# A change to a kernel

A Trainium2 kernel in Tile. Each change is traced through the code before it is run; then its result is given, and at the end why.

## The inputs

From the reference program:

~~~python
D_MODEL = 1024
BATCH = 1
SEQ = 256
DEPTH = 2
D_FF = 2816
N_EVEN = (DEPTH + 1) // 2
N_ODD = DEPTH // 2
N_ADA = 9
EPS = 1e-6
NEG_INF = -1e30
Q_BLOCK = 128
CONV_WIDTH = 512
CONV_GROUPS = 8
CONV_TAPS = 3
MLA_HEADS = 8
MLA_NOPE = 64
MLA_ROPE = 32
MLA_V = 64
Q_LORA = 256
KV_LORA = 128
ROPE_THETA = 10000.0
HY_IN = 3 * CONV_WIDTH + Q_LORA + KV_LORA + MLA_ROPE
HY_MIX = CONV_WIDTH + MLA_HEADS * MLA_V
NSA_HEADS = 16
NSA_KV_HEADS = 2
NSA_GROUP = NSA_HEADS // NSA_KV_HEADS
NSA_DK = 64
CMP_BLOCK = 32
CMP_STRIDE = 16
CMP_HID = 128
SLC_BLOCK = 64
N_SEL = 8
WINDOW = 512
FORCE_SCORE = 1e4
NSA_KV_W = 2 * NSA_KV_HEADS * NSA_DK
NSA_IN = NSA_HEADS * NSA_DK + 3 * NSA_KV_W + 3 * NSA_HEADS
HEAD_DIM = 64
MEM_DIM = D_MODEL // 4
MEM_HEADS = MEM_DIM // HEAD_DIM
MEM_LEN = 256
FOX_DIM = D_MODEL - MEM_DIM
FOX_HEADS = FOX_DIM // HEAD_DIM
CONV_DIM = D_MODEL - MEM_DIM
CONV_WIDTH_2 = 31
D_FF_2 = ((8 * D_MODEL // 3 + 127) // 128) * 128
N_EXPERTS = 8
TOP_K = 2
DEPTH_3 = 1
def setup_inputs(seed=0):
    out = dict(first_inputs(seed))
    for name, value in second_inputs(seed + 1).items():
        if name != "x":
            out[name + "_2"] = value
    for name, value in third_inputs(seed + 2).items():
        if name != "x":
            out[name + "_3"] = value
    return out
def setup_inputs(seed=0):
    import zlib
    import numpy as np
    out = dict(_drawn_inputs(seed))
    spreads = {}
    factors = {'hy_q_norm': 7.921,
     'hy_kv_norm': 8.0,
     'nsa_cmp_pe': 3.291,
     'nsa_gate_b': 6.179,
     'norm_mix_2': 4.004,
     'norm_mem_2': 8.0,
     'g_mq_2': 8.0,
     'g_mk_2': 8.0,
     'fox_g_q_2': 5.473,
     'fox_g_k_2': 4.301,
     'conv_b_in_2': 5.188,
     'conv_ln_g_2': 2.843,
     'conv_ln_b_2': 3.45,
     'q_norm_g_3': 5.06,
     'k_norm_g_3': 4.608,
     'norm_xattn_g_3': 6.756,
     'norm_mem_g_3': 4.302,
     'xq_norm_g_3': 7.039,
     'xk_norm_g_3': 6.845,
     'conv_b_3': 36.603,
     'norm_ffn_g_3': 3.67}
    for name, (base, spread) in spreads.items():
        noise = np.random.default_rng([zlib.crc32(name.encode()), seed]).standard_normal(out[name].shape)
        drawn = base * np.exp(spread * noise) if base else spread * noise
        out[name] = __import__('jax').numpy.asarray(drawn.astype(out[name].dtype))
    for name, factor in factors.items():
        out[name] = (out[name] * factor).astype(out[name].dtype)
    return out
~~~

## The kernel

This version passes the check below. Parts that the changes do not touch are left out, as marked.

~~~python
import math
from contextlib import ExitStack
import numpy as np
import concourse.bass as bass
import concourse.tile as tile
from concourse import mybir
from concourse.bass import ds
from concourse.masks import make_identity
F32 = mybir.dt.float32
F32R = mybir.dt.float32r
BF = mybir.dt.bfloat16
I32 = mybir.dt.int32
AF = mybir.ActivationFunctionType
OP = mybir.AluOpType
AX = mybir.AxisListType
PSUM = bass.MemoryType.PSUM
P = 128
D = 1024
KD = D // P
S = 256
FF = 2816
# ... lines 22 to 26 left out
class Packed:
    def __init__(self, nc, shapes):
# ... lines 29 to 32 left out
        for key, (shape, dtype) in shapes.items():
            n = int(np.prod(shape))
            self.aps[key] = nc.dram_tensor(f"w_{key}", (n,), mybir.dt.from_np(np.dtype(dtype)),
# ... lines 36 to 44 left out
    def flat(self, key, off, ap):
        a = self.aps[key]
        return bass.AP(tensor=a.tensor, offset=a.offset + off, ap=ap)
# ... lines 48 to 81 left out
        cols.append((n, 8, lambda a, n=n: chunked(a[n + "_3"][0])))
# ... lines 83 to 132 left out
class Norm:
# ... lines 134 to 155 left out
        return bd.rsqrt(bd.small(1, tag="r"), v, 1)
    def scale(self, t, act=False):
# ... lines 158 to 165 left out
    def turn(self, t, halves=(0, 1)):
# ... lines 167 to 169 left out
        hs = []
        for i in halves:
# ... lines 172 to 175 left out
            hv = bd.tmp().rearrange("p (c q) -> p c q", q=P)
# ... lines 177 to 189 left out
        for c0, hv in hs:
# ... lines 191 to 195 left out
class Router(Norm):
# ... lines 197 to 200 left out
    def scale(self, t, act=False):
# ... lines 202 to 206 left out
    def turn(self, t):
        bd, nc = self.bd, self.bd.nc
        zt = []
        for c in range(0, KD, 4):
            p = bd.transposes(self.xn[t][:, c * P:], 4)
            z = bd.tmp().rearrange("p (c q) -> p c q", q=P)
            (nc.scalar.copy if c else nc.vector.tensor_copy)(z, p)
            zt += [z[:, k] for k in range(4)]
        lp = bd.ps()
        for k, z in enumerate(zt):
            bd.mm(lp[:, :8], z, self.wr[:, k], k == 0, k == KD - 1)
        lg, rank = self.lg[:, t], self.rank[:, t]
        nc.vector.tensor_copy(lg, lp[:, :8])
        a, b = (bd.tile(bd.rp, [P, 8, 8], n) for n in ("la", "lb"))
        mine, theirs = lg[:, :, None].to_broadcast([P, 8, 8]), lg[:, None, :].to_broadcast([P, 8, 8])
        nc.vector.tensor_tensor(b, theirs, mine, op=OP.is_equal)
        nc.vector.tensor_tensor(a, theirs, mine, op=OP.is_gt)
        nc.vector.tensor_tensor(b, b, self.lower, op=OP.mult)
        nc.vector.tensor_tensor(a, a, b, op=OP.add)
        nc.vector.tensor_reduce(rank, a, axis=AX.X, op=OP.add)
        nc.vector.tensor_scalar(self.mask[:, t], rank, 2.0, None, op0=OP.is_lt)
class Build:
    RAW, PART, SPLIT = 6, 1024, 4
    ON_DVE = (31, 31, 31, 4, 0, 0)
    def __init__(self, tc, pk, consts, out, stop=None, start=None, plan=None):
        self.tc, self.nc, self.pk, self.consts, self.result = tc, tc.nc, pk, consts, out
        self.stop, self.start = stop, start
        self.nid = 0
        self.plan, self.record = plan, []
        self.asked = self.loaded = self.cut = self.freed = 0
        self.raws, self.ready = {}, {}
# ... lines 238 to 244 stand in the diff
        self.wp = ctx.enter_context(tc.tile_pool(name="wp", bufs=self.SPLIT))
        self.tp = ctx.enter_context(tc.tile_pool(name="tp", bufs=4))
        self.sp = ctx.enter_context(tc.tile_pool(name="sp", bufs=2))
        self.hp = ctx.enter_context(tc.tile_pool(name="hp", bufs=1))
        self.pp = ctx.enter_context(tc.tile_pool(name="pp", bufs=8, space=PSUM))
    def name(self, s):
        self.nid += 1
        return f"{s}_{self.nid}"
    def const(self, shape, dt, n):
        return self.cp.tile(shape, dt, tag=n, name=n)
    def tmp(self, cols=512, dt=F32, tag="tmp", bufs=None):
        kw = {} if bufs is None else {"bufs": bufs}
        return self.tp.tile([P, cols], dt, tag=tag, name=self.name(tag), **kw)
    def small(self, cols=32, dt=F32, tag="sm", bufs=2):
        return self.sp.tile([P, cols], dt, tag=tag + str(cols), name=self.name(tag), bufs=bufs)
    def ps(self):
        return self.pp.tile([P, 512], F32, tag="ps", name=self.name("ps"))
    def tile(self, pool, shape, tag, bufs=1, dt=F32):
        return pool.tile(shape, dt, tag=tag, name=self.name(tag), bufs=bufs)
    def setup(self):
        nc = self.nc
        self.x = self.const([P, 2, D], F32, "x")
        self.ident = self.const([P, P], F32, "ident")
# ... lines 268 to 280 left out
        t = pool.tile(list(a.shape), F32, tag="tmp" if pool is self.tp else n, name=self.name(n))
        self.nc.gpsimd.dma_start(t, a)
        return t
    def load_row(self, key, off, n, pool, rows=P):
# ... lines 285 to 292 left out
        for n, w, _ in COLS[i]:
# ... lines 294 to 298 left out
    def defer(self, f, wait=0):
        self.pending.append((f, wait))
    def run_pending(self, last=False):
        fs, self.pending = self.pending, []
        for f, wait in fs:
            if wait and not last:
                self.pending.append((f, wait - 1))
            else:
                f()
    def feed(self, n=1):
        for _ in range(min(n, len(self.fill))):
# ... lines 310 to 314 left out
        for _ in range(min(n, len(self.bg))):
# ... lines 316 to 318 left out
    def fetch(self, item, c0, c1):
        key, gather, n, _ = item
        t = self.wp.tile([P, self.PART], F32, tag="raw", name=self.name("raw"), bufs=self.RAW)
        src = self.pk.take(key, P, c1 - c0, lambda a: gather(a).reshape(P, n)[:, c0:c1])
# ... lines 323 to 343 left out
    def wtile(self, key, idx, k0, k1, cols):
# ... lines 345 to 351 left out
        if self.plan is None:
# ... lines 353 to 368 left out
    def split(self, parts, n, w, pool=None):
        nc = self.nc
        pool = pool or self.wp
        h = pool.tile([P, 2048], F32R, tag="wh", name=self.name("wh"))
        l = pool.tile([P, 2048], F32R, tag="wl", name=self.name("wl"))
        o = 0
# ... lines 375 to 381 stand in the diff
        self.nc.tensor.matmul(out, lhsT, rhs, start=start, stop=stop)
    def token_gemm(self, ps, xs, w, first, last):
        wh, wl = w
        for k, (a, b) in enumerate(xs):
            self.mm(ps, a, wh[:, k], first and k == 0, False)
            self.mm(ps, a, wl[:, k], False, False)
            self.mm(ps, b, wh[:, k], False, last and k == len(xs) - 1)
    def chunks(self, xs, k0=0, k1=None):
        k1 = xs[0].shape[1] if k1 is None else k1
# ... lines 391 to 393 left out
    def gemm(self, xs, groups, skew=False, half=None):
        kc = len(xs)
        outs, tiles = [], []
        for key, idx, cols in groups:
            w = sum(c1 - c0 for c0, c1 in cols)
            step = min(kc, 2048 // w)
            ps = [self.ps()[:, :w] for _ in range(2)]
            outs.append(ps)
            for k0 in range(0, kc, step):
                tiles.append((ps, key, idx, k0, min(kc, k0 + step), cols))
        if skew:
# ... lines 405 to 411 stand in the diff
                    self.token_gemm(ps[u], self.of(xs, u, k0, k1), w, k0 == 0, k1 == kc)
                    self.feed()
                if i == len(tiles) - 1:
                    self.late += t == 1 or not skew
                elif not skew or t == 1:
                    self.free()
                if not skew and i == min(1, len(tiles) - 1):
                    self.run_pending()
            if half is not None:
                half(t, [ps[t] for ps in outs])
        return outs
    def channel_gemm(self, xs, key, idx, cols, outs):
        kc = len(xs)
        tiles = [(k0, k0 + 4, self.wtile(key, idx, k0, k0 + 4, cols)) for k0 in range(0, kc, 4)]
        for c, out in enumerate(outs):
            for k0, k1, (wh, wl) in tiles:
                for k in range(k0, k1):
                    h, l = xs[k]
                    a, b = wh[:, k - k0, c * P:(c + 1) * P], wl[:, k - k0, c * P:(c + 1) * P]
                    self.mm(out, a, h, k == 0, False)
                    self.mm(out, a, l, False, False)
                    self.mm(out, b, h, False, k == kc - 1)
# ... lines 434 to 437 left out
    def out_steps(self, xs, key, idx, norm=None, gate=None, held=3):
        kc = len(xs)
        tiles = [(k, min(k + 2, kc)) for k in range(0, kc, 2)]
        held = min(held, len(tiles))
        if norm is not None:
            norm = norm()
# ... lines 444 to 447 left out
        row = None
        def work(t, n, k0, k1, w):
            if acc[t] is None:
                acc[t] = [self.ps() for _ in range(2)]
            ws = tuple(v[:, :, n * 512:(n + 1) * 512] for v in w)
# ... lines 453 to 467 left out
        ws = []
# ... lines 469 to 499 left out
        for _ in self.out_steps(*args):
# ... lines 501 to 528 left out
        return self.rsqrt(self.small(1, tag="r"), v, 1)
# ... lines 530 to 532 left out
        self.nc.vector.tensor_tensor(l, src, h.bitcast(F32), op=OP.subtract)
    def pair(self, pool, shape, tag, bufs=1):
        return tuple(pool.tile(shape, F32R, tag=tag + x, name=self.name(tag + x), bufs=bufs) for x in "hl")
    def norm(self, a, b=None):
# ... lines 537 to 547 left out
        self.aux = []
# ... lines 549 to 554 left out
            t = pool.tile([P, D], F32, tag="aux", name=self.name("aux"), bufs=bufs)
# ... lines 556 to 585 left out
        r = self.tile(self.fp, [P, D], "row")
# ... lines 587 to 591 left out
        def spread():
            for n in range(2):
                p = self.ps()
                sl = slice(n * 512, (n + 1) * 512)
                self.mm(p, self.ones, r[:, sl], True, True)
                nc.scalar.activation(r[:, sl], p, AF.Copy, scale=factor)
            return r
        return spread
    def add_rows(self, t, n, ps, gate=None):
# ... lines 601 to 606 left out
        nc.vector.tensor_tensor(x, ps, x, op=OP.add)
    def ffn(self, ka, ia, a0, kb, ib, b0, kd, idn, norm=None, gate=None):
        nc, tc = self.nc, self.tc
        xs = self.chunks(self.hT)
# ... lines 611 to 631 left out
    def transposes(self, src, n, w=P, rows=P):
        p = self.ps()
        for c in range(n):
            self.nc.tensor.transpose(p[:w, c * rows:(c + 1) * rows], src[:, c * w:(c + 1) * w],
                                     self.ident[:rows, :rows])
        return p[:w, :n * rows].rearrange("p (c q) -> p c q", q=rows)
# ... lines 638 to 682 left out
        def turn(u, i):
            n = len(u["sub"]) * u["nk"] // P
            p = self.transposes(u["e"], n)
            et = self.tile(pool, [P, 512], "et", 3)
            u["et"] = et[:, :n * P].rearrange("p (c q) -> p c q", q=P)
            if i % 2:
                nc.scalar.copy(u["et"], p)
            else:
                nc.vector.tensor_copy(u["et"], p)
# ... lines 692 to 722 left out
        for _, f in late:
            f()
    def half_done(self, o, n, t, xs, c0):
        def done():
            self.turn_split(o, n, t, xs, c0)
            if t == 0 and self.out is not None:
                self.refill(self.out, 5)
        return done
    def attend_out(self, pool, jobs, xs, key, idx, norm=None, gate=None):
        self.out = self.out_steps(xs, key, idx, norm, gate, 4)
        self.attend(pool, jobs)
        for _ in self.out:
            pass
        self.out = None
    def spread(self, r, d):
        return r[:, :, None].to_broadcast([P, r.shape[1], d])
    def scaled_out(self, o, dv):
        def out(h0, h1, ps, r):
            self.nc.vector.tensor_tensor(o[:, h0 * dv:h1 * dv].rearrange("p (h d) -> p h d", d=dv), ps, self.spread(r, dv),
                                         op=OP.mult)
# ... lines 743 to 757 left out
        return self.rsqrt(self.small(m, tag="hr"), v, m)
# ... lines 759 to 793 left out
    def heads_T(self, dst, src, n, w, t):
        f = src.rearrange("p h d -> p (h d)")
        for h in range(0, n, 4):
            m = min(4, n - h)
            p = self.transposes(f[:, h * w:], m, w)
            d = dst[:w, h:h + m, t * P:(t + 1) * P]
            if (h // 4 + t) % 2:
                self.nc.vector.tensor_copy(d, p)
            else:
                self.nc.scalar.copy(d, p)
# ... lines 804 to 816 left out
        xs = self.chunks(hT)
# ... lines 818 to 841 left out
                def turn():
                    for t in range(2):
                        self.head_T(ys[t], 4, self.col(f"g_mk{i}"), kt.rearrange("p (j q) -> p j q", j=2), t)
                    nc.gpsimd.dma_start(k, kt)
# ... lines 846 to 853 left out
                def turn(t=t, y=y):
                    k = self.tmp()
                    self.cross_T(y, "xk_norm_g", k.rearrange("p (c q) -> p c q", c=4), 0, 0)
                    d = self.kept3[:, g * D:(g + 1) * D].rearrange("p (c q) -> p c q", c=4)
                    nc.gpsimd.dma_start(d[:, :, t * P:(t + 1) * P], k.rearrange("p (c q) -> p c q", c=4))
# ... lines 859 to 877 left out
    def refill(self, steps, n):
        self.fill += [lambda: next(steps, None)] * n
# ... lines 880 to 933 left out
    def memory_job(self, t, mq, mk, mv, o, done=None):
        row = lambda h: slice((h // 2) * 64, (h // 2) * 64 + 64)
        heads = [(mq[row(h), h % 2, t * P:(t + 1) * P], mk[row(h), h % 2], lambda b, h=h: mv[:, b, h * 64:(h + 1) * 64])
                 for h in range(4)]
# ... lines 938 to 944 left out
    def hybrid(self, norm):
        tc, nc = self.tc, self.nc
        xs = self.chunks(self.hT)
        with ExitStack() as ctx:
            outer = ctx.enter_context(tc.tile_pool(name=self.name("hy"), bufs=1))
            conv = self.pair(outer, [P, 4, S], "conv")
            qT = self.tile(outer, [96, 8, S], "qT")
            kT = self.tile(outer, [96, 8, S], "kT")
            v = self.tile(outer, [P, 2, 8, 64], "v")
            with tc.tile_pool(name=self.name("hyi"), bufs=1) as pool:
# ... lines 955 to 977 left out
                def turn():
                    for t in range(2):
                        p = self.transposes(cn[t], 3)
                        h = self.tmp()
                        for c in range(3):
                            g = self.col("hy_q_norm", c) if c < 2 else self.col("hy_kv_norm", 0)
                            nc.scalar.activation(h[:, c * P:(c + 1) * P], p[:, c], AF.Copy, scale=g)
                        sl = slice(t * P, (t + 1) * P)
                        self.store_split((cs[0][:, :, sl], cs[1][:, :, sl]),
                                         h[:, :384].rearrange("p (c q) -> p c q", q=P))
                self.defer(turn, 1)
                def conv_part(c):
                    a, b = self.ps(), self.ps()
                    u, gc, gb = a[:, :S], a[:, S:], b[:, :S]
# ... lines 992 to 1008 left out
                for t in range(2):
                    k = self.tile(pool, [P, 8, 96], "k", 2)
                    for i in range(2):
                        kv = kp[i][t].rearrange("p (h d) -> p h d", d=128)
# ... lines 1013 to 1016 left out
                qp = self.gemm(cq, [("hy_w_uq", 0, [(c, c + 384)]) for c in (0, 384)])
                for t in range(2):
                    q = self.tile(pool, [P, 8, 96], "q", 2)
                    for i in range(2):
                        nc.scalar.copy(q[:, 4 * i:4 * i + 4], qp[i][t].rearrange("p (h d) -> p h d", d=96))
                    self.rope(pool, q[:, :, 64:], q[:, :, 64:], cos[:, t], sin[:, t], 8, 16)
                    self.defer(lambda q=q, t=t: self.heads_T(qT, q, 8, 96, t), 1)
                conv_part(2)
                conv_part(3)
                self.run_pending(True)
            with tc.tile_pool(name=self.name("hya"), bufs=1) as pool:
                mix = self.pair(pool, [P, 4, S], "mix")
                jobs = []
                for t in range(2):
                    heads = [(qT[:, h, t * P:(t + 1) * P], kT[:, h], lambda b, h=h: v[:, b, h]) for h in range(8)]
                    o = self.tile(pool, [P, 512], "o")
                    jobs.append({"t": t, "heads": heads, "scale": 96 ** -0.5, "causal": True, "dv": 64, "guard": True,
                                 "out": self.scaled_out(o, 64), "done": self.half_done(o, 4, t, mix, 0)})
                self.attend_out(pool, jobs, self.chunks(conv) + self.chunks(mix), "hy_w_out", 0, norm,
                                lambda: self.ada_gate(0, 1, 1.0))
    def nsa(self, norm):
        tc, nc = self.tc, self.nc
        xs = self.chunks(self.hT)
# ... lines 1040 to 1084 stand in the diff
                    for g in range(2):
                        src = kvT[r, g]
                        win = bass.AP(tensor=kvT.tensor, offset=src.offset, ap=[src.ap[0], [1, 32], [16, 15]])
# ... lines 1088 to 1125 stand in the diff
                                nc.vector.tensor_tensor(o[:, h0:h1], ps, self.spread(r, 64), op=OP.mult)
                                if h0 == 0:
                                    more[t] = self.compressed(pool, t, qh, kc, vc, unseen, g3, o)
                                next(more[t], None)
                                return
                            y = self.tmp()
                            yv = y.rearrange("p (h d) -> p h d", d=64)
                            nc.vector.tensor_tensor(yv, ps, self.spread(r, 64), op=OP.mult)
                            nc.vector.tensor_tensor(o[:, h0:h1], o[:, h0:h1], yv, op=OP.add)
                            if h0 == 0:
                                next(more[t], None)
# ... lines 1137 to 1142 stand in the diff
        last, self.aux_last = self.aux_last, 0
        while self.aux:
            self.background()
        self.aux_last = last
        return [self.compress_weight(b) for b in range(3)]
    def compress_weight(self, b):
        w = self.fp.tile([P, D], F32, tag="aux", name=self.name("cw"), bufs=3)
# ... lines 1150 to 1156 stand in the diff
            w = ws[b] if b < 3 else self.compress_weight(b)
            for l in range(8):
# ... lines 1159 to 1172 stand in the diff
        bc = lambda m, n: m[:, None, t * 15:(t + 1) * 15].to_broadcast([P, n, 15])
# ... lines 1174 to 1180 stand in the diff
        nc.vector.tensor_reduce(mx, e, axis=AX.X, op=OP.max)
        nc.vector.tensor_scalar(mx, mx, 0.1 * NEG, None, op0=OP.max)
        nc.vector.tensor_tensor(e, e, self.spread(mx, 15), op=OP.subtract)
        nc.scalar.activation(e, e, AF.Exp, scale=0.125)
        r = self.small(16, tag="rc")
        nc.vector.tensor_reduce(r, e, axis=AX.X, op=OP.add)
        nc.vector.tensor_scalar(r, r, 1e-20, None, op0=OP.max)
        nc.vector.reciprocal(r, r)
        nc.vector.tensor_tensor(r, r, g3[:, :, 0], op=OP.mult)
        yield
        et = self.tmp()[:120, :2 * P].rearrange("p (g q) -> p g q", q=P)
        nc.scalar.copy(et, self.transposes(e.rearrange("p h n -> p (h n)"), 2, 120))
        yield
        for g in range(2):
            p = self.ps()
            self.mm(p, et[:, g], vc[g].rearrange("p r d -> p (r d)"), True, True)
            y = self.tmp()
            yv = y.rearrange("p (h d) -> p h d", d=64)
            nc.vector.tensor_tensor(yv, p.rearrange("p (h d) -> p h d", d=64), self.spread(r[:, g * 8:(g + 1) * 8], 64),
                                    op=OP.mult)
            nc.vector.tensor_tensor(o[:, g * 8:(g + 1) * 8], o[:, g * 8:(g + 1) * 8], yv, op=OP.add)
    def fox(self, norm):
        tc, nc = self.tc, self.nc
        xs = self.chunks(self.hT)
        with ExitStack() as ctx:
            outer = ctx.enter_context(tc.tile_pool(name=self.name("fx"), bufs=1))
            qT = self.tile(outer, [66, 12, S], "qT")
            kT = self.tile(outer, [66, 12, S], "kT")
# ... lines 1209 to 1211 left out
            with tc.tile_pool(name=self.name("fxi"), bufs=1) as pool:
# ... lines 1213 to 1220 left out
                p, = self.gemm(xs, [("fox_w_in_2", 0, [(2304, 2572)])], True)
                for t in range(2):
                    f, n, e = (self.small(12, tag=x) for x in ("lfa", "lfb", "lfc"))
                    nc.vector.tensor_tensor(f, p[t][:, :12], bf, op=OP.add)
                    nc.vector.scalar_tensor_tensor(n, f, -1.0, f, op0=OP.mult, op1=OP.min)
                    nc.scalar.activation(e, n, AF.Exp)
# ... lines 1227 to 1238 left out
                for w, dst, g in ((768, kT, gk), (0, qT, gq)):
                    ps = self.gemm(xs, [("fox_w_in_2", 0, [(w + o, w + o + 384)]) for o in (0, 384)])
                    for t in range(2):
                        y = self.tile(pool, [P, 12, 66], "y", 2)
                        vs = self.small(12, tag="fv")
# ... lines 1244 to 1253 left out
                        one, own = (64, 65) if w == 0 else (65, 64)
                        nc.vector.memset(y[:, :, one], 1.0)
                        nc.vector.tensor_scalar(y[:, :, own], cs[:, t], 1.0 if w == 0 else -1.0, None, op0=OP.mult)
                        def turn(y=y, dst=dst, g=g, t=t):
                            f = y.rearrange("p h d -> p (h d)")
                            for h in range(0, 12, 4):
                                tr = self.transposes(f[:, h * 66:], 4, 66)
                                d = dst[:, h:h + 4, t * P:(t + 1) * P]
                                if h == 4:
                                    nc.vector.tensor_scalar(d, tr, g, None, op0=OP.mult)
                                else:
                                    nc.scalar.activation(d, tr, AF.Copy, scale=g)
# ... lines 1266 to 1273 left out
            with tc.tile_pool(name=self.name("fxa"), bufs=1) as pool:
                mix = self.pair(pool, [P, KD, S], "mix")
                jobs = []
                for t in range(2):
                    o = self.tile(pool, [P, D], "o")
                    jobs.append(self.memory_job(t, mq, mk, mv, o[:, 768:]))
                    heads = [(qT[:, h, t * P:(t + 1) * P], kT[:, h], lambda b, h=h: v[:, b, h]) for h in range(12)]
# ... lines 1281 to 1286 left out
    def conformer(self, norm):
        tc, nc = self.tc, self.nc
        xs = self.chunks(self.hT)
        with ExitStack() as ctx:
            outer = ctx.enter_context(tc.tile_pool(name=self.name("cf"), bufs=1))
# ... lines 1292 to 1341 left out
            with tc.tile_pool(name=self.name("cfi"), bufs=1) as pool:
# ... lines 1343 to 1347 left out
                def turn():
                    b = [self.ps() for _ in range(2)]
                    for t in range(2):
                        for i in range(4):
                            o = (i // 2) * S + t * P
                            nc.tensor.transpose(b[i % 2][:, o:o + P], ys[t][:, i * P:(i + 1) * P], self.ident)
                    for c in range(2):
                        glu(4 + c, b[c][:, :S], b[c][:, S:])
                    for t in range(2):
                        self.head_T(ms[t], 4, self.col("g_mq1"), mq, t)
                    self.refill(self.attend_steps(pool, jobs), 10)
# ... lines 1359 to 1383 left out
            with tc.tile_pool(name=self.name("cfn"), bufs=1) as pool:
# ... lines 1385 to 1389 left out
                for h in halves:
                    nc.vector.scalar_tensor_tensor(cv[:, h], mu[:, None, :].to_broadcast([P, 3, S]), -1.0 / 768, cv[:, h],
# ... lines 1392 to 1395 left out
                for t in range(2):
                    for c in range(6):
                        self.mm(ss[:, t:t + 1], sq[:, c, t * P:(t + 1) * P], self.ones[:, :1], c == 0, c == 5)
                v = self.small(2, tag="lnv")
                nc.vector.tensor_scalar(v, ss[:, :2], 1.0 / 768, EPS, op0=OP.mult, op1=OP.add)
                r = self.rsqrt(self.small(2, tag="lnr"), v, 2)
                dg = self.tmp()[:, :S]
                nc.vector.tensor_tensor(dg.rearrange("p (t q) -> p t q", t=2), self.ident[:, None, :].to_broadcast([P, 2, P]),
                                        r[:, :, None].to_broadcast([P, 2, P]), op=OP.mult)
                self.feed(2)
                rb = self.ps()[:, :S]
                self.mm(rb, self.ones, dg, True, True)
                for c in range(0, 6, 2):
                    h = slice(c, c + 2)
                    nc.vector.tensor_tensor(cv[:, h], cv[:, h], rb[:, None, :].to_broadcast([P, 2, S]), op=OP.mult)
                    for k in range(c, c + 2):
                        nc.scalar.activation(cv[:, k], cv[:, k], AF.Silu, scale=self.col("conv_ln_g", k),
# ... lines 1413 to 1419 stand in the diff
        self.nc.gpsimd.dma_start(wr, self.pk.take("moe_router_2", P, 64, lambda a: a[0].reshape(KD, P, 8).transpose(1, 0, 2)))
        lower = self.tile(self.rp, [P, 64], "lower")
        self.nc.gpsimd.dma_start(lower, self.consts["lower"])
        self.rt = Router(self, [self.x[:, t] for t in range(2)], g, wr, lower)
        return self.rt
    def route(self, outer):
        tc, nc = self.tc, self.nc
        rt = self.rt
        zs = self.pair(outer, [P, 2, D], "z")
# ... lines 1429 to 1431 left out
        with tc.tile_pool(name=self.name("rt"), bufs=1) as pool:
# ... lines 1433 to 1435 left out
            self.run_pending()
            self.feed(1)
            p = self.ps()
            self.mm(p[:, 0:8], before, mask[:, 0], True, True)
            self.mm(p[:, 8:16], self.ones, mask[:, 0], True, False)
            self.mm(p[:, 8:16], before, mask[:, 1], False, True)
            self.mm(p[:, 16:24], self.ones, mask[:, 0], True, False)
# ... lines 1443 to 1463 left out
    def gather(self, pool, zs, slot, pos, mask, gate, n, bufs=2):
# ... lines 1465 to 1469 left out
        of = oh.bitcast(F32)
# ... lines 1471 to 1494 left out
        steps = [hot] + [lambda k=k: chunk(k) for k in range(KD)] + [back]
        return (xt, sg, ot), steps
    def experts(self, pool, todo, hooks=None):
# ... lines 1498 to 1500 left out
        def up(e, j):
            xs, _, _, weights = todo[e]
# ... lines 1503 to 1514 left out
            hs = self.pair(pool, [P, 4, P], "aT", 2)
            acts[e, j] = hs
            def turn():
                self.store_split(hs, self.transposes(g, 4))
            self.defer(turn)
        def down(e, j):
# ... lines 1521 to 1523 left out
            hs = self.chunks(acts.pop((e, j)))
# ... lines 1525 to 1530 left out
            if j == 6:
                _, sg, ot, _ = todo[e]
# ... lines 1533 to 1551 left out
        self.run_pending()
    def moe(self):
        tc, nc = self.tc, self.nc
        with ExitStack() as ctx:
            outer = ctx.enter_context(tc.tile_pool(name=self.name("moe"), bufs=1))
            slot = self.load("slot", outer)
            zs, mask, gate, pos, most = self.route(outer)
            with tc.tile_pool(name=self.name("moi"), bufs=1) as pool:
                todo, hooks = [], {}
                def prepare(e0):
                    es = (e0, e0 + 1)
                    (xt, sg, ot), steps = self.gather(pool, zs, slot, *([a[:, :, e] for e in es] for a in (pos, mask, gate)), 2)
                    for i, e in enumerate(es):
                        def weights(kind, j, b, e=e):
                            if kind == "down":
                                k = 4 * j + 2 * b
                                return self.wtile("moe_w_down_2", (0, e), k, k + 2, [(0, D)])
                            return self.wtile(f"moe_w_{kind}_2", (0, e), 4 * b, 4 * b + 4, [(512 * j, 512 * j + 512)])
                        sl = slice(i * P, (i + 1) * P)
                        todo[e] = ([(xt[:, k, 0, sl], xt[:, k, 1, sl]) for k in range(KD)], sg[:, i:i + 1], ot[:, i], weights)
                    return steps
                todo = [None] * 8
# ... lines 1574 to 1580 stand in the diff
                    def first(e0=e0):
                        steps = prepare(e0)
                        steps[0]()
                        for j, part in ((2, steps[1:3]), (3, steps[3:5]), (4, steps[5:7]), (5, steps[7:])):
                            hooks[e0 - 1, j] = part
# ... lines 1586 to 1588 left out
    def crowded(self, outer, slot, zs, mask, gate, pos, most):
        tc, nc = self.tc, self.nc
        n = nc.values_load(most[0:1, 0:1], min_val=0, max_val=S)
        size = 3584 * D
        with tc.If(n > P):
            with tc.For_i(0, 8, 1) as e, tc.tile_pool(name=self.name("mox"), bufs=1) as pool:
# ... lines 1595 to 1597 left out
                nc.vector.tensor_scalar(cols[0], cols[0], float(P), None, op0=OP.subtract)
                (xt, sg, ot), steps = self.gather(pool, zs, slot, [cols[0]], [cols[1]], [cols[2]], 1, 1)
                for f in steps:
# ... lines 1601 to 1627 left out
                ys.append(self.tile(pool, [P, 512], "py", 2))
# ... lines 1629 to 1641 left out
    def third_mix(self, norm):
        tc, nc = self.tc, self.nc
        xs = self.chunks(self.hT)
        with ExitStack() as ctx:
            outer = ctx.enter_context(tc.tile_pool(name=self.name("tm"), bufs=1))
            mix = self.pair(outer, [P, KD, S], "mix")
            qT = self.tile(outer, [P, 4, S], "qT")
            kT = self.tile(outer, [P, 4, S], "kT")
            v = self.tile(outer, [P, 2, 512], "v")
            with tc.tile_pool(name=self.name("tmi"), bufs=1) as pool:
# ... lines 1652 to 1662 left out
                def half(t, ps):
                    r = self.head_rstd(ps, 8, 64)
                    for i, dst in enumerate((qT, kT)):
                        y, a, b = (self.tile(pool, [P, 8, 64], n, 2) for n in ("ry", "ra", "rb"))
                        rk = r[:, 8 * i:8 * i + 8].rearrange("p (i j) -> p i j", i=2)
                        nc.vector.tensor_tensor(y.rearrange("p (j i) d -> p i j d", i=2),
                                                ps[i].rearrange("p (i j d) -> p i j d", i=2, d=64),
                                                rk[:, :, :, None].to_broadcast([P, 2, 4, 64]), op=OP.mult)
                        wide = lambda w: w[:, None, t].to_broadcast([P, 8, 64])
                        nc.vector.tensor_tensor(a, y, wide(tabs[2 * i]), op=OP.mult)
                        nc.vector.tensor_tensor(b, y, wide(tabs[2 * i + 1]), op=OP.mult)
                        z = self.tile(pool, [P, 8, 64], "z", 4)
                        nc.vector.tensor_tensor(z[:, :, :32], a[:, :, :32], b[:, :, 32:], op=OP.subtract)
                        nc.vector.tensor_tensor(z[:, :, 32:], a[:, :, 32:], b[:, :, :32], op=OP.add)
                        def turn(z=z, dst=dst):
                            nc.scalar.copy(dst[:, :, t * P:(t + 1) * P], self.transposes(z.rearrange("p h d -> p (h d)"), 4))
                        self.defer(turn, t)
# ... lines 1680 to 1698 left out
    def cross(self, norm):
        tc, nc = self.tc, self.nc
        xs = self.chunks(self.hT)
        with ExitStack() as ctx:
            outer = ctx.enter_context(tc.tile_pool(name=self.name("xa"), bufs=1))
            qT = self.tile(outer, [P, KD, S], "qT")
            kT = self.tile(outer, [P, KD, S], "kT")
# ... lines 1706 to 1708 left out
            def half(t, ps):
                for i, y in enumerate(self.cross_norm(ps)):
                    def turn(i=i, y=y):
                        self.cross_T(y, "xq_norm_g", qT, 4 * i, t)
                    if t:
                        self.fill.append(turn)
                    else:
                        self.defer(turn)
# ... lines 1717 to 1731 left out
        xs = self.chunks(self.hT)
# ... lines 1733 to 1755 left out
                def turn(j=j, ys=ys):
                    ps = [self.ps() for _ in range(2)]
                    for t in range(2):
                        for i in range(4):
                            o = (i % 2) * S + t * P
                            nc.tensor.transpose(ps[i // 2][:, o:o + P], ys[t][:, i * P:(i + 1) * P], self.ident)
                    finish(j, ps)
# ... lines 1763 to 1779 left out
        for half in range(2):
# ... lines 1781 to 1821 left out
        self.done = False
# ... lines 1823 to 1843 left out
            with tc.tile_pool(name="fp", bufs=1) as self.fp:
# ... lines 1845 to 1877 left out
    pk = Packed(nc, shapes)
# ... lines 1879 to 1904 left out
~~~

## The check

Each version is built for the chip and then run in the instruction-level simulator with its race detector on. The run must end, and the outputs must be finite and agree with the reference within bounds. A version can fail by a data race, a semaphore race, a deadlock, NaN or inf, wrong values, a read of memory that it has not written, or a refusal by the build. The simulator fills memory that was never written with NaN and refuses most reads of bytes that still belong to an earlier tile. Tile gives a tile its slot at its first write; tiles of one tag take their slots in the order in which the code first writes them, while other ready work may be reordered; a deadlock over slots is found when the kernel is built. The race detector takes semaphore waits and drains, with what follows from them, as order. Queue order serves between TensorE's matmuls and transposes, except in the row-tile case below; on another engine it does not order a compute instruction's write after an earlier compute instruction's read, whatever the distance. It also counts as data races, when nothing orders them, two engines on one PSUM bank and 32-partition quadrant, reads included; two matmuls from different row tiles of one tiling mode into one bank and quadrant; and two Pool instructions in which different Q7 cores both read or both write the same 16 partitions, the cores being counted from each operand's start partition. A wait on an engine's compute instruction covers its earlier compute instructions. Most reads of SBUF or PSUM bytes last written under another tensor's name are refused, padding included.

## Change 1, to the kernel above

~~~diff
--- before.py
+++ after.py
@@ -238,7 +238,7 @@
         self.bg, self.pending, self.fill = [], [], []
         self.owed = self.rate = self.late = 0
         self.out = self.early = None
-        self.hold = False
+        self.on_pool = False
     def pools(self, ctx):
         tc = self.tc
         self.cp = ctx.enter_context(tc.tile_pool(name="cp", bufs=1))
@@ -375,7 +375,7 @@
         for t in parts:
             c = slice(o, o + t.shape[1])
             nc.scalar.copy(h[:, c], t)
-            (nc.gpsimd if self.hold else nc.vector).tensor_tensor(l[:, c], t, h[:, c].bitcast(F32), op=OP.subtract)
+            (nc.gpsimd if self.on_pool else nc.vector).tensor_tensor(l[:, c], t, h[:, c].bitcast(F32), op=OP.subtract)
             o = c.stop
         return (h[:, :n].rearrange("p (k w) -> p k w", w=w), l[:, :n].rearrange("p (k w) -> p k w", w=w))
     def mm(self, out, lhsT, rhs, start, stop):
@@ -405,7 +405,7 @@
             ws = [self.wtile(key, idx, k0, k1, cols) for _, key, idx, k0, k1, cols in tiles]
         for t in range(2 if skew else 1):
             for i, (ps, key, idx, k0, k1, cols) in enumerate(tiles):
-                if skew and t == 0 and i == len(tiles) - 1:
+                if skew and i == len(tiles) - 1:
                     self.run_pending()
                 w = ws[i] if skew else self.wtile(key, idx, k0, k1, cols)
                 for u in ([t] if skew else range(2)):
@@ -1040,45 +1040,48 @@
         with ExitStack() as ctx:
             outer = ctx.enter_context(tc.tile_pool(name=self.name("ns"), bufs=1))
             qT = self.tile(outer, [P, 8, S], "qT")
-            kT = self.tile(outer, [P, 2, S], "kT")
+            kT = self.tile(outer, [P, 2, 2, S], "kT")
             kv = self.tile(outer, [P, 2, 512], "kv")
             gs = self.tile(outer, [P, 2, 48], "gs")
             kc = self.tile(outer, [P, 32], "kc")
             vc = [self.tile(outer, [120, 8, 64], f"vc{g}") for g in range(2)]
             own, unseen = (self.load(n, outer) for n in ("own", "unseen"))
+            w2 = self.tile(outer, [P, 3, 64], "w2")
+            for i, j in enumerate((0, 0, 1)):
+                nc.gpsimd.dma_start(w2[:, i], self.pk.flat("nsa_cmp_w2", j * P * 64, [[64, P], [1, 64]]))
             with tc.tile_pool(name=self.name("nsi"), bufs=1) as pool:
                 kvT = self.tile(pool, [P, 2, S], "kvT")
                 gb = self.load_row("nsa_gate_b", 0, 48, pool)
-                w2 = self.tile(pool, [P, 3, 64], "w2")
-                for i, j in enumerate((0, 0, 1)):
-                    nc.gpsimd.dma_start(w2[:, i], self.pk.flat("nsa_cmp_w2", j * P * 64, [[64, P], [1, 64]]))
                 cw = self.compress_weights()
                 blk = self.tile(pool, [P, 32, 2, 2, 15], "blk")
                 nc.gpsimd.memset(blk, 0.0)
-                pc, pk = self.gemm(xs, [("nsa_w_in", 0, [(1024, 1536)]), ("nsa_w_in", 0, [(1536, 1840)])], True)
-                for t in range(2):
+                def keys(j, t, src):
+                    y = self.tile(pool, [P, 2, P], "ks", 4)
+                    nc.scalar.copy(y[:, 0], src)
+                    for g in range(2):
+                        nc.vector.tensor_copy(y[:, 1, g * 64:(g + 1) * 64], src[:, (1 - g) * 64:(2 - g) * 64])
+                    def turn():
+                        nc.vector.tensor_copy(kT[:, j, :, t * P:(t + 1) * P],
+                                              self.transposes(y.rearrange("p i d -> p (i d)"), 2))
+                    return turn
+                def queries(c, t, src):
+                    y = self.tile(pool, [P, 4, P], "q", 4)
+                    (nc.scalar.copy if t else nc.vector.tensor_copy)(y, src.rearrange("p (h d) -> p h d", d=P))
+                    return lambda: self.heads_T(qT[:, 4 * c:4 * c + 4], y, 4, P, t)
+                def half(t, ps):
+                    pc, pq = ps
                     kvc = self.tile(pool, [P, 2, P], "kvc", 2)
                     nc.scalar.copy(kvc.rearrange("p g (j d) -> p g j d", d=64),
-                                   pc[t][:, :256].rearrange("p (j g d) -> p g j d", j=2, g=2))
-                    nc.vector.tensor_copy(kv[:, t, :256], pc[t][:, 256:])
-                    nc.scalar.copy(kv[:, t, 256:], pk[t][:, :256])
-                    z = self.small(48, tag="gz")
-                    nc.vector.tensor_tensor(z, pk[t][:, 256:], gb, op=OP.add)
-                    nc.scalar.activation(z, z, AF.Exp, scale=-1.0)
-                    nc.vector.tensor_scalar(z, z, 1.0, None, op0=OP.add)
-                    nc.vector.reciprocal(gs[:, t], z)
-                    def turn(t=t, kvc=kvc):
-                        self.heads_T(kvT, kvc, 2, P, t)
-                        p = self.ps()
-                        for j in range(2):
-                            nc.tensor.transpose(p[:, j * P:(j + 1) * P], kv[:, t, j * 256:j * 256 + P], self.ident)
-                        nc.vector.tensor_copy(kT[:, :, t * P:(t + 1) * P], p[:, :256].rearrange("p (j q) -> p j q", q=P))
-                    self.defer(turn)
+                                   pc[:, :256].rearrange("p (j g d) -> p g j d", j=2, g=2))
+                    turns = [lambda: self.heads_T(kvT, kvc, 2, P, t), keys(0, t, pc[:, 256:384]), queries(0, t, pq)]
+                    nc.scalar.copy(kv[:, t, :P], pc[:, 384:])
+                    for f in turns:
+                        self.defer(f)
+                self.gemm(xs, [("nsa_w_in", 0, [(1024, 1536)]), ("nsa_w_in", 0, [(0, 512)])], True, half)
                 mem = self.memory_rows("mem_2")
-                pq, = self.gemm(xs, [("nsa_w_in", 0, [(0, 512)])])
-                qs = [self.tile(pool, [P, 8, 2, 64], "q", 2) for _ in range(2)]
-                for t in range(2):
-                    (nc.scalar.copy if t else nc.vector.tensor_copy)(qs[t][:, :, 0], pq[t].rearrange("p (r d) -> p r d", d=64))
+                pq, = self.gemm(xs, [("nsa_w_in", 0, [(512, 1024)])])
+                for t in range(2):
+                    self.defer(queries(1, t, pq[t]))
                 pe = self.col("cmp_pe")
                 for j in range(2):
                     r = slice(64 * j, 64 * j + 64)
@@ -1088,38 +1091,34 @@
                         nc.vector.tensor_tensor(blk[r, :, j, g], win, pe[r, :, None].to_broadcast([64, 32, 15]), op=OP.add)
                 for t in range(2):
                     mem.all(t)
-                steps = self.compress(pool, cw, blk)
+                steps = self.compress(cw, blk, w2, kc, vc, own)
                 self.refill(steps, 4)
-                pq, = self.gemm(xs, [("nsa_w_in", 0, [(512, 1024)])])
+                pk, = self.gemm(xs, [("nsa_w_in", 0, [(1536, 1840)])])
                 self.drain()
-                hs = next(steps)
-                for t in range(2):
-                    (nc.scalar.copy if t else nc.vector.tensor_copy)(qs[t][:, :, 1], pq[t].rearrange("p (r d) -> p r d", d=64))
-                for t in range(2):
-                    self.heads_T(qT, qs[t].rearrange("p r g d -> p r (g d)"), 8, P, t)
-                p = self.ps()
-                self.mm(p[:, :30], w2[:, 0:2].rearrange("p i d -> p (i d)"), hs[:, 0], True, True)
-                nc.vector.tensor_copy(kc[:, :30], p[:, :30])
-                for g in range(2):
-                    rep = self.tile(pool, [P, 8, 15], "rep")
-                    nc.vector.tensor_copy(rep, hs[:, 1, None, g * 15:(g + 1) * 15].to_broadcast([P, 8, 15]))
-                    p = self.ps()
-                    self.mm(p[:120, :64], rep.rearrange("p r n -> p (r n)"), w2[:, 2], True, True)
-                    vs = self.tile(pool, [P, 64], "vs")
-                    nc.scalar.copy(vs[:120], p[:120, :64])
-                    nc.vector.tensor_tensor(vc[g], vs[:120, None, :].to_broadcast([120, 8, 64]),
-                                            own[:120, :, None].to_broadcast([120, 8, 64]), op=OP.mult)
+                self.run_pending()
+                turns = []
+                for t in range(2):
+                    turns.append(keys(1, t, pk[t][:, :P]))
+                    nc.scalar.copy(kv[:, t, P:256], pk[t][:, P:256])
+                    z = self.small(48, tag="gz")
+                    nc.vector.tensor_tensor(z, pk[t][:, 256:], gb, op=OP.add)
+                    nc.scalar.activation(z, z, AF.Exp, scale=-1.0)
+                    nc.vector.tensor_scalar(z, z, 1.0, None, op0=OP.add)
+                    nc.vector.reciprocal(gs[:, t], z)
+                for f in turns:
+                    f()
             with tc.tile_pool(name=self.name("nsa"), bufs=1) as pool:
                 mix = self.pair(pool, [P, KD, S], "mix")
                 jobs, more = [], {}
                 for t in range(2):
                     ts = slice(t * P, (t + 1) * P)
-                    o = self.tile(pool, [P, 16, 64], "o")
+                    o = self.fp.tile([P, D], F32, tag="aux", name=self.name("o"), bufs=3).rearrange("p (h d) -> p h d", d=64)
                     g3 = gs[:, t].rearrange("p (h j) -> p h j", j=3)
-                    qh = [qT[(h // 8) * 64:(h // 8) * 64 + 64, h % 8, ts] for h in range(16)]
+                    rows = [slice((h % 2) * 64, (h % 2) * 64 + 64) for h in range(16)]
+                    qh = [qT[rows[h], h // 2, ts] for h in range(16)]
                     for j in range(2):
-                        heads = [(qh[h], kT[(h // 8) * 64:(h // 8) * 64 + 64, j],
-                                  lambda b, h=h, j=j: kv[:, b, j * 256 + 128 + (h // 8) * 64:][:, :64]) for h in range(16)]
+                        heads = [(qh[h], kT[rows[h], j, (h // 8 + h) % 2],
+                                  lambda b, h=h, j=j: kv[:, b, j * P + (h // 8) * 64:][:, :64]) for h in range(16)]
                         def out(h0, h1, ps, r, j=j, o=o, g3=g3, t=t, qh=qh):
                             nc.vector.tensor_tensor(r, r, g3[:, h0:h1, 1 + j], op=OP.mult)
                             if j == 0:
@@ -1137,6 +1136,7 @@
                         done = self.half_done(o.rearrange("p h d -> p (h d)"), 8, t, mix, 0) if j else None
                         jobs.append({"t": t, "heads": heads, "scale": 0.125, "causal": True, "dv": 64, "guard": True,
                                      "out": out, "done": done})
+                self.refill(steps, 3)
                 self.refill(self.memory_2(mem), 19)
                 self.attend_out(pool, jobs, self.chunks(mix), "nsa_w_out", 0, norm, lambda: self.ada_gate(1, 1, 1.0))
     def compress_weights(self):
@@ -1150,7 +1150,7 @@
         self.nc.gpsimd.dma_start(w, self.pk.take("nsa_cmp_w1", P, D, lambda a: np.concatenate(
             [a[0, j].reshape(32, 64, P)[b * 8:(b + 1) * 8].transpose(1, 0, 2) for j in range(2)], 0)))
         return w
-    def compress(self, pool, ws, blk):
+    def compress(self, ws, blk, w2, kc, vc, own):
         nc = self.nc
         hid = self.ps()[:, :60]
         for b in range(4):
@@ -1159,14 +1159,24 @@
                 self.mm(hid, w[:, l * P:(l + 1) * P], blk[:, b * 8 + l].rearrange("p j g n -> p (j g n)"),
                         b == 0 and l == 0, b == 3 and l == 7)
             yield
-        hs = self.tile(pool, [P, 2, 30], "hs")
-        hv = hs.rearrange("p j n -> p (j n)")
-        e = self.tile(pool, [P, 60], "ce")
+        hs, e = (self.tmp()[:, :60] for _ in range(2))
         nc.scalar.activation(e, hid, AF.Exp, scale=-1.0)
         nc.vector.tensor_scalar(e, e, 1.0, None, op0=OP.add)
         nc.vector.reciprocal(e, e)
-        nc.vector.tensor_tensor(hv, hid, e, op=OP.mult)
-        yield hs
+        nc.vector.tensor_tensor(hs, hid, e, op=OP.mult)
+        rep = self.tmp()[:, :240].rearrange("p (g r n) -> p g r n", g=2, r=8)
+        nc.vector.tensor_copy(rep, hs[:, 30:].rearrange("p (g n) -> p g n", g=2)[:, :, None, :].to_broadcast([P, 2, 8, 15]))
+        yield
+        p = self.ps()
+        self.mm(p[:, :30], w2[:, 0:2].rearrange("p i d -> p (i d)"), hs[:, :30], True, True)
+        nc.vector.tensor_copy(kc[:, :30], p[:, :30])
+        for g in range(2):
+            p = self.ps()
+            self.mm(p[:120, :64], rep[:, g].rearrange("p r n -> p (r n)"), w2[:, 2], True, True)
+            vs = self.tmp()[:, :64]
+            nc.scalar.copy(vs[:120], p[:120, :64])
+            nc.vector.tensor_tensor(vc[g], vs[:120, None, :].to_broadcast([120, 8, 64]),
+                                    own[:120, :, None].to_broadcast([120, 8, 64]), op=OP.mult)
     def compressed(self, pool, t, qh, kc, vc, unseen, g3, o):
         nc = self.nc
         e = self.tile(pool, [P, 16, 15], "ec")
@@ -1174,7 +1184,7 @@
         for g in range(2):
             s = self.ps()
             for h in range(8):
-                self.mm(s[:, h * 15:(h + 1) * 15], qh[g * 8 + h], kc[g * 64:(g + 1) * 64, g * 15:(g + 1) * 15], True, True)
+                self.mm(s[:, h * 15:(h + 1) * 15], qh[g * 8 + h], kc[(h % 2) * 64:(h % 2) * 64 + 64, g * 15:(g + 1) * 15], True, True)
             nc.vector.tensor_tensor(e[:, g * 8:(g + 1) * 8], s[:, :120].rearrange("p (h n) -> p h n", n=15), bc(unseen, 8),
                                     op=OP.add)
         mx = self.small(16, tag="mxc")
@@ -1413,7 +1423,7 @@
                                              bias=self.col("conv_ln_b", k))
                     self.store_split((mix[0][:, h], mix[1][:, h]), cv[:, h])
                 for i, _ in enumerate(self.out_steps(self.chunks(mix), "conv_w_out_2", 0, norm)):
-                    self.hold = norm is not None and i == 4
+                    self.on_pool = norm is not None and i == 4
     def router(self):
         g = self.load_row("norm_ffn_2", D, D, self.rp)
         wr = self.tile(self.rp, [P, 64], "wr")
@@ -1574,7 +1584,7 @@
                 steps = prepare(0)
                 steps[0]()
                 self.drain()
-                self.hold = False
+                self.on_pool = False
                 for f in steps[1:]:
                     f()
                 for e0 in (2, 4, 6):
~~~

### Trace

1. Hunks in order.
- `hold` becomes `on_pool` in `__init__`, `split`, `conformer` and `moe`: a rename.
- `gemm`: with `skew`, `run_pending()` now runs before the last tile for t = 0 and for t = 1.
- `nsa` head: `kT` becomes [P, 2, 2, S]; `w2` moves to `outer`; new helpers `keys` (tag "ks", 4 slots), `queries` (tag "q", 4 slots) and `half`; first gemm takes columns 1024:1536 and 0:512; `kv` is written at `:P`; second gemm takes 512:1024.
- `compress` gets `w2, kc, vc, own`; third gemm takes 1536:1840; `drain`, `run_pending`, `keys(1, ...)`, `kv[:, t, P:256]`, gates.
- Attention: `o` moves to tag "aux" of `fp` (3 slots); `qh` and `kT` rows follow `h % 2`; the `kv` offset becomes `j * P`.
- `self.refill(steps, 3)` precedes the memory refill.
- `compress`: `hs`, `e`, `rep`, `vs` come from `tmp`; the `kc` and `vc` work moves in behind a `yield`.
- `compressed`: the `kc` rows become `(h % 2) * 64`; the output stays `s[:, h * 15:(h + 1) * 15]`.

2. Rename. All four printed uses change together. Whether lines left out name `hold` cannot be seen.

3. Extra `run_pending`. In `nsa` each group has w = 512, step = 4, so there are 4 tiles. `half(0, ...)` defers three turns, which run at t = 1, i = 3. `half(1, ...)` defers three more, which run in the next, unskewed gemm at `i == min(1, len(tiles) - 1)` = 1. Do the turns find their sources written? `kvc`, `y` of `keys` and `y` of `queries` are written inside `half` before the deferral, so they do. PSUM at t = 1: four gemm tiles plus the transposes' tiles, the t = 0 pair already drained, within 8 slots. Other skewed callers (such as `fox`, `third_mix`, `cross`) at most see deferred work run earlier; their lines are partly left out.

4. `kvT` before `blk`. `win` reads `kvT` for all 256 tokens after the second gemm. The t = 1 `heads_T(kvT, kvc, 2, P, t)` is traced inside that gemm, by step 3, ahead of the read. Closed by `if not skew and i == min(1, len(tiles) - 1): self.run_pending()`.

5. Slots. Tag "q": `queries(0,0)`, `(0,1)`, `(1,0)`, `(1,1)`, four tiles in four slots. Tag "ks": four tiles in four slots. The `queries(1, t)` turns run at i = 1 of the third gemm: w = 304, step = 6, two tiles. No tile waits on a later reader.

6. `qT` layout. `y` is [P, 4, 128]; chunk c' of 128 columns holds heads 2c' and 2c'+1. After `heads_T`, head h lies in `qT[(h % 2) * 64:..., h // 2]`, which `qh` reads. All eight chunks and both token halves are written.

7. `kT` layout. `y[:, 0]` = [g0 | g1], `y[:, 1]` = [g1 | g0]. After the transposes, variant i has group (r + i) % 2 at row half r. Head h uses r = h % 2, i = (h // 8 + h) % 2. h = 0: r 0, i 0, g0. h = 1: r 1, i 1, g0. h = 8: r 0, i 1, g1. h = 15: r 1, i = 16 % 2 = 0, g1. Each equals h // 8. In `keys`, ScalarE and VectorE both read `src` in one PSUM bank; Tile serializes two engines on one bank of one tensor.

8. `kv`. `kv[:, t, :P]` takes `pc[:, 384:]`, the old `kv[128:256]`; `kv[:, t, P:256]` takes `pk[t][:, P:256]`, the old `kv[384:512]`. The read `j * P + (h // 8) * 64` spans 0 to 255. Columns 256:512 are neither written nor read.

9. `compress` steps. Calls 1 to 4 run the four weight blocks. Call 5, from `refill(steps, 3)`, writes `hs` and `rep`; call 6 writes `kc` and `vc`; call 7 meets the end and `next(steps, None)` returns. `hid` holds a PSUM slot until call 5, and `hs`, `rep` hold `tmp` slots between calls 5 and 6. Do they land before `compressed` reads `kc`? That depends on the `feed` calls in `attend`, which are left out. The `mem.all` norms and the order of "aux" writes against `o` are also left out: `compress_weight(3)` is traced in call 4, before both `o` tiles.

10. `kc` values. `w2[:, 0:2]` holds matrix 0 twice (`(0, 0, 1)`), so rows 0:64 and 64:128 of `kc` are equal. Rows by `h % 2` give the same numbers, and match the start partition of `qh[g * 8 + h]`, since (8g + h) % 2 = h % 2.

11. The matmuls of `compressed`. Before the change, for fixed g all eight matmuls had `qh` and `kc` at partition 64g, so each tile `s = self.ps()` was written from one row tile. Now, for g = 0: h = 0 has lhsT `qT[0:64, 0, ts]`, rhs `kc[0:64, 0:15]`, out `s[:, 0:15]`. h = 1 has lhsT `qT[64:128, 0, ts]`, rhs `kc[64:128, 0:15]`, out `s[:, 15:30]`. h = 4 is at row 0 into columns 60:75; h = 7 at row 64 into 105:120. The Trainium skill, "TensorE: Matmul & The Clock Gate", states that the row tile position comes from the start partition of the operands, and that matmuls in distinct row groups run concurrently. All eight have K = 64 and M = 128, one tiling mode, and write partitions 0 to 127 of one [P, 512] fp32 tile, a single 2 KiB bank. Does anything separate neighbours? The loop holds only `self.mm`, and Tile gives two TensorE instructions queue order only, which does not serve across row tiles. An operand wait on `kc` or `qT` is a wait on another engine's write, not on the previous matmul. The Trainium skill, "PSUM — Partial Sum Buffer", states that writes from different row tiles into one bank and quadrant collide and that software must synchronize them. The pair h = 0, h = 1 is such a conflict, in all four quadrants, and it recurs for each neighbour, g and t.

12. The main attention also alternates row halves per head now. How `attend` assigns score banks is left out; `memory_job` alternates rows by `h // 2` there, which does not settle this case.

13. Space. `kT` grows by 2 KiB, "q" stays 8 KiB, "ks" adds 4 KiB; the two `o` tiles leave the attention pool. The total cannot be formed from the printed lines.

14. Weighing. Layouts, slots and first writes in steps 3 to 10 close or rest on unseen lines. The conflict of step 11 follows from printed lines and holds on every schedule once `compressed` is first advanced by `next(more[t], None)`. A build-time deadlock or lack of space would come earlier, but nothing printed shows one. The forecast is a data race: a PSUM bank conflict between row tiles 0 and 64 on tile `s`.

Verdict before the run: it fails with a data race (chance of passing: 10 in 100).

### Result

The version failed with a data race.

~~~text
PsumBankConflict: PSUM bank conflict (core 0): PE WRITE(ps_1212_6573) and the earlier PE WRITE(ps_1212_6573) both use PSUM bank 1, partitions 0-31, and nothing orders them: the earlier instruction is PE instruction #3459 and engine PE is only synchronized with PE instructions through #3454. PSUM collision: two Tensor Engine matmuls from different row tiles (stationary operands at SBUF partitions 0 and 64, tiling mode 64x128) write the same PSUM bank quadrant (partitions 0-127 and 0-127) without ordering. The PE array runs different row tiles of one tiling mode concurrently; on trn2 this is NRT error 1004 (PSUM_COLLISION) at 4 or more fp32 columns per matmul and silently wrong sums at 1-2 columns.
Prior Instruction I-6574 :  PE Matmult out=[dt.float32@ps_1212_6573_set:[[512, 128], [1, 128]]] in=[dt.float32@kT_1110_6068_set:[[1024, 64], [1, 128]], dt.float32@qT_1109_6067_set:[[2048, 64], [1, 128]]] start_tensor_calc=True stop_tensor_calc=False tile_size=(64, 128) tile_position=(0, 0) 
Current Instruction I-6576 :  PE Matmult out=[dt.float32@ps_1212_6573_set+128:[[512, 128], [1, 128]]] in=[dt.float32@kT_1110_6068_set+65792:[[1024, 64], [1, 128]], dt.float32@qT_1109_6067_set+131072:[[2048, 64], [1, 128]]] start_tensor_calc=True stop_tensor_calc=False tile_size=(64, 128) tile_position=(64, 0) 
~~~

## Trying a fix

The message names the main score matmuls, which step 12 left open, not step 11's. I-6574 writes columns 0:128 of `ps_1212_6573` from row tile 0. I-6576 writes 128:256 from row tile 64: `qT` offset 131072 is 64 rows of 2048, and `kT` offset 65792 is 64 rows of 1024 plus 256. These are heads 0 and 1. `rows` by `h % 2` set it off; `attend` likely packs up to four consecutive heads per bank. A repair must give each aligned four one row half, keeping the early transposes of each query gemm. `queries` can pair heads c and c + 4 while staging; ordering inside `attend` would touch left-out lines. `compressed` has the same slip: eight heads in one bank, so each four needs its own PSUM tile.

~~~diff
--- before.py
+++ after.py
@@ -1067,5 +1067,6 @@
                 def queries(c, t, src):
                     y = self.tile(pool, [P, 4, P], "q", 4)
-                    (nc.scalar.copy if t else nc.vector.tensor_copy)(y, src.rearrange("p (h d) -> p h d", d=P))
+                    (nc.scalar.copy if t else nc.vector.tensor_copy)(y.rearrange("p c (i d) -> p i c d", i=2),
+                                                                     src.rearrange("p (i c d) -> p i c d", i=2, d=64))
                     return lambda: self.heads_T(qT[:, 4 * c:4 * c + 4], y, 4, P, t)
                 def half(t, ps):
@@ -1115,8 +1116,8 @@
                     o = self.fp.tile([P, D], F32, tag="aux", name=self.name("o"), bufs=3).rearrange("p (h d) -> p h d", d=64)
                     g3 = gs[:, t].rearrange("p (h j) -> p h j", j=3)
-                    rows = [slice((h % 2) * 64, (h % 2) * 64 + 64) for h in range(16)]
-                    qh = [qT[rows[h], h // 2, ts] for h in range(16)]
+                    rows = [slice((h // 4 % 2) * 64, (h // 4 % 2) * 64 + 64) for h in range(16)]
+                    qh = [qT[rows[h], h // 8 * 4 + h % 4, ts] for h in range(16)]
                     for j in range(2):
-                        heads = [(qh[h], kT[rows[h], j, (h // 8 + h) % 2],
+                        heads = [(qh[h], kT[rows[h], j, (h // 8 + h // 4) % 2],
                                   lambda b, h=h, j=j: kv[:, b, j * P + (h // 8) * 64:][:, :64]) for h in range(16)]
                         def out(h0, h1, ps, r, j=j, o=o, g3=g3, t=t, qh=qh):
@@ -1182,9 +1183,10 @@
         e = self.tile(pool, [P, 16, 15], "ec")
         bc = lambda m, n: m[:, None, t * 15:(t + 1) * 15].to_broadcast([P, n, 15])
-        for g in range(2):
+        for g in range(4):
             s = self.ps()
-            for h in range(8):
-                self.mm(s[:, h * 15:(h + 1) * 15], qh[g * 8 + h], kc[(h % 2) * 64:(h % 2) * 64 + 64, g * 15:(g + 1) * 15], True, True)
-            nc.vector.tensor_tensor(e[:, g * 8:(g + 1) * 8], s[:, :120].rearrange("p (h n) -> p h n", n=15), bc(unseen, 8),
+            r = (g % 2) * 64
+            for h in range(4):
+                self.mm(s[:, h * 15:(h + 1) * 15], qh[g * 4 + h], kc[r:r + 64, (g // 2) * 15:(g // 2 + 1) * 15], True, True)
+            nc.vector.tensor_tensor(e[:, g * 4:(g + 1) * 4], s[:, :60].rearrange("p (h n) -> p h n", n=15), bc(unseen, 4),
                                     op=OP.add)
         mx = self.small(16, tag="mxc")
~~~

Heads 0:4 and 8:12 sit at row 0, 4:8 and 12:16 at row 64, so an aligned group of two or four stays in one row tile, and each tile of `compressed` holds one such group. `kT` variants 0, 1, 1, 0 give groups 0, 0, 1, 1. `compressed` now takes four PSUM tiles instead of two, each read at once, so slots should still turn over. The main risks are the grouping in unseen `attend` and whether `kc` and `vc` are fed in time. Chance of passing: 84 in 100.

The patched version passed the check.

The pass bears out both halves together: aligned fours keep one row half, and `kc` and `vc` arrive in time; the patched version was not run on a chip. It cures the fault by keeping the row halves apart rather than by ordering the matmuls, and keeps the early turns, at the price of two more PSUM tiles and VectorE adds per t. That `attend` packs aligned fours was a guess. "each four needs its own PSUM tile" is false: 0:4 and 8:12 share row 0 and could share one. "A repair must give each aligned four one row half" is too strong: a bank of its own for each row half, or an order between the matmuls, would also meet the rule. The `compressed` hunk was not tested alone.

## Why change 1 failed

The deciding rule is in the message and in the Trainium skill, "PSUM — Partial Sum Buffer": matmuls from different row tiles of one tiling mode may not write one bank and quadrant unsynchronized, even in disjoint columns. Before the change rows followed `h // 8`, so heads that shared a score tile likely shared a row tile; the matmul lines of `attend` are left out.

A chip would meet the fault too in `compressed`, whose 64-row matmuls follow one another with nothing between: at 15 columns that page gives error 1004.

The trace in hindsight. The rule was right but the place was wrong. Step 11 decided the forecast with `s` in `compressed`; the run stopped earlier, in the main attention. Step 14's "on tile `s`" is false for the first failure: `compressed` starts only from `out`, after the first scores. Step 12 saw the real site and left it open on left-out lines, although the printed `len(u["sub"]) * u["nk"] // P` hints that heads share a tile; the result settles it. Step 9's "call 7 meets the end" is false: call 6 already does. The `compressed` conflict was not reached, nor run alone; the patched version lacks it. The build raised no deadlock or space refusal. Steps 2, 3, 9 and 13 also rested on left-out lines.

To carry over. When a change moves 64-row matmul operands so that neighbouring heads start at partitions 0 and 64, check every consumer of that head list, earliest first, for matmuls from both row tiles that write one PSUM bank and quadrant with nothing to order them, whether or not their heads are neighbours. A shared helper that packs heads into a bank counts even if its own lines are unchanged.
